# A change to a kernel

A Trainium2 kernel in Tile. Each change is traced through the code before it is run; then its result is given, and at the end why.

## The inputs

From the reference program:

~~~python
D_MODEL = 1024
BATCH = 1
SEQ = 512
DEPTH = 2
MIX_WIDTH = D_MODEL
RWKV_WIDTH = MIX_WIDTH // 2
HEAD_SIZE = 64
RWKV_HEADS = RWKV_WIDTH // HEAD_SIZE
DECAY_LORA = 64
AAA_LORA = 64
MV_LORA = 32
GATE_LORA = 128
RWKV_COLS = 3 * RWKV_WIDTH + DECAY_LORA + AAA_LORA + GATE_LORA
POOL_WIDTH = MIX_WIDTH - RWKV_WIDTH
POOL_WINDOWS = (2, 4, 8, 16)
POOL_GROUP = POOL_WIDTH // len(POOL_WINDOWS)
IN_COLS = RWKV_COLS + POOL_WIDTH
GN_EPS = 64e-5
NORM_EPS = 1e-6
N_KEYS = 128
N_EXPERTS = N_KEYS * N_KEYS
PEER_HEADS = 8
PEER_QDIM = 256
PEER_HALF = PEER_QDIM // 2
PEER_TOPK = 16
TOK_BLOCK = 128
kernel_name = "hybrid_rwkv7_pool_peer_adaln"
~~~

The reference program's inputs, by name, type and shape:

~~~text
x: float32 [1, 512, 1024]
c: float32 [1, 1024]
ada_w: float32 [2, 1024, 6144]
ada_b: float32 [2, 6144]
ln1_g: float32 [2, 1024]
w_in: float32 [2, 1024, 2304]
mu_shift: float32 [2, 1792]
w0: float32 [2, 512]
w_up: float32 [2, 64, 512]
a0: float32 [2, 512]
a_up: float32 [2, 64, 512]
g_up: float32 [2, 128, 512]
vres_down: float32 [1, 1024, 32]
vres_mu: float32 [1, 32]
vres_v0: float32 [1, 512]
vres_up: float32 [1, 32, 512]
k_k: float32 [2, 512]
k_a: float32 [2, 512]
r_k: float32 [2, 8, 64]
lnx_g: float32 [2, 512]
lnx_b: float32 [2, 512]
pool_w: float32 [2, 4, 128, 128]
pool_scale: float32 [2, 512]
w_out: float32 [2, 1024, 1024]
ln2_g: float32 [2, 1024]
peer_q: float32 [2, 1024, 2048]
peer_keys: float32 [2, 8, 2, 128, 128]
peer_u: float32 [2, 16384, 1024]
peer_v: float32 [2, 16384, 1024]
lnf_g: float32 [1024]
~~~

## The kernel

This version passes the check below. Parts that the changes do not touch are left out, as marked.

~~~python
import math
from contextlib import ExitStack
import numpy as np
import concourse.bass as bass
import concourse.tile as tile
from concourse import mybir
F32 = mybir.dt.float32
F32R = mybir.dt.float32r
F16 = mybir.dt.float16
I32 = mybir.dt.int32
U32 = mybir.dt.uint32
AF = mybir.ActivationFunctionType
ALU = mybir.AluOpType
PSUM = bass.MemoryType.PSUM
DRAM = bass.MemoryType.DRAM
P = 128
T = 512
NT = T // P
D = 1024
ND = D // P
L = 2
CH = 32
NCH = T // CH
CDEC = math.exp(-0.5)
NK = 128
TOPK = 16
NH = 8
GT = 1
TD = T - GT * P
NTD = NT - GT
SPILL = 64
GPRE = 48
NS0 = 6
GSP = 0.5
NROW = 6
AHEAD = 1
NWSP = 3
WAHEAD = 3
GSC = 4096.0
LAG = 2
S2 = 40
TB = 8
GB = 32
IG = 4
NEG = -3.0e38
NB = [TOPK // (a + 1) for a in range(TOPK)]
OFF = [sum(NB[:a]) for a in range(TOPK)]
NC = sum(NB)
VEC = [("ln1", 8), ("ln2", 8), ("adab", 48), ("mu", 14), ("vmu", 1), ("a0", 4), ("v0", 4), ("kk", 4), ("ka", 4),
       ("rk", 4), ("lng", 4), ("lnb", 4), ("psc", 4)]
VOFF = {}
_o = 0
for _n, _w in VEC:
    VOFF[_n] = (_o, _w)
    _o += _w
NVEC = _o
CONSTS = [("ident", 128), ("le", 128), ("lt", 128), ("bones", 128), ("iota", 128), ("cnt", 4 * 16), ("bmean", 128),
          ("hsel", 2), ("hmean", 2), ("one", 1)]
COFF = {}
_o = 0
for _n, _w in CONSTS:
    COFF[_n] = (_o, _w)
    _o += _w
NCONST = _o
SM_WUP, SM_AUP, SM_GUP, SM_VUP, SM_POOL = 0, 512, 1024, 512, 1536
NSM = 2048
def const_array():
# ... lines 68 to 70 left out
    c = {
# ... lines 72 to 77 left out
        "hmean": ((s // 64) == np.arange(2)[None, :]) / 64.0,
        "iota": np.broadcast_to(r[None, :], (P, P)),
        "cnt": np.broadcast_to(np.concatenate([1.0 / np.minimum(np.arange(1, 17), w) for w in (2, 4, 8, 16)])[None, :], (P, 64)),
        "bmean": ((s // 64) == (t // 64)) / 64.0,
    }
    return np.concatenate([np.asarray(c[n], np.float32) for n, _ in CONSTS], axis=1)
def body(ctx, tc, A, tap=None):
    nc = tc.nc
    V, S, G, TE = nc.vector, nc.scalar, nc.gpsimd, nc.tensor
    tap = tap or (lambda *a: None)
    pers = ctx.enter_context(tc.tile_pool(name="pers", bufs=1))
    st = ctx.enter_context(tc.tile_pool(name="st", bufs=3))
    hh = ctx.enter_context(tc.tile_pool(name="hh", bufs=16))
    s2 = ctx.enter_context(tc.tile_pool(name="s2", bufs=S2))
    pss = ctx.enter_context(tc.tile_pool(name="pss", bufs=2, space=PSUM))
    dr = ctx.enter_context(tc.tile_pool(name="dr", bufs=1, space=DRAM))
    cnt = [0]
    def nm(p):
        cnt[0] += 1
        return f"{p}{cnt[0]}"
    psp = [None]
    def bank(shape=(P, T)):
        return psp[0].tile(list(shape), F32, tag="ps", name=nm("ps"))
    def sbank(shape=(P, T)):
        return pss.tile(list(shape), F32, tag="pss", name=nm("pss"))
    def s2t(name, shape=(P, T), dt=F32):
        return s2.tile(list(shape), dt, tag="s2", name=nm(name))
    def hht(name, shape=(P, T), dt=F32R):
        return hh.tile(list(shape), dt, tag="hh", name=nm(name))
    ct = pers.tile([P, ND], F32, name="ct")
    nc.sync.dma_start(ct, A["cT"])
    sc_ = pers.tile([P, ND], F32, name="silu_c")
    S.activation(sc_, ct, AF.Sigmoid)
    V.tensor_tensor(sc_, sc_, ct, op=ALU.mult)
    const = pers.tile([P, NCONST], F32, name="const")
    nc.sync.dma_start(const, A["const"])
    def C(n):
        o, w = COFF[n]
        return const[:, o:o + w]
    ident = C("ident")
    epsn = pers.tile([P, 1], F32, name="epsn")
    V.memset(epsn, 1e-6)
    epsg = pers.tile([P, 1], F32, name="epsg")
    V.memset(epsg, 64e-5)
    vecs = []
    for l in range(L):
        v = pers.tile([P, NVEC], F32, name=f"vec{l}")
        nc.sync.dma_start(v, A["vec"][l])
        vecs.append(v)
    lnf = pers.tile([P, ND], F32, name="lnf")
    nc.sync.dma_start(lnf, A["lnf"])
    x = []
    for k in range(ND):
        x.append(s2t("x"))
        nc.sync.dma_start(x[k], A["xT"][:, k])
    mods = [pers.tile([P, 48], F32, name=f"mod{l}") for l in range(L)]
    A1 = [pers.tile([P, ND], F32, name=f"A1_{l}") for l in range(L)]
    A2 = [pers.tile([P, ND], F32, name=f"A2_{l}") for l in range(L)]
    def ada_acc(l, g, side=False, early=False):
        acc = s2t("acc")
        for q in range(4):
            w = [s2t("ada") for _ in range(2)] if early else st.tile([P, 2, T], F32, tag="raw", name=nm("raw"))
            if early:
                for kk in range(2):
                    nc.sync.dma_start(w[kk], A["ada"][l, g, q, :, kk])
            else:
                nc.sync.dma_start(w, A["ada"][l, g, q])
                w = [w[:, 0], w[:, 1]]
            for kk in range(2):
                k = 2 * q + kk
                if side:
                    S.activation(acc if k == 0 else w[kk], w[kk], AF.Copy, scale=sc_[:, k:k + 1])
                    if k > 0:
                        G.tensor_tensor(acc, acc, w[kk], op=ALU.add)
                elif k == 0:
                    V.tensor_scalar(acc, w[kk], sc_[:, 0:1], None, op0=ALU.mult)
                else:
                    V.scalar_tensor_tensor(acc, w[kk], sc_[:, k:k + 1], acc, op0=ALU.mult, op1=ALU.add)
        return acc
    def ada_mod(l, g, acc):
        pt = sbank((P, 4))
        for m in range(4):
            TE.matmul(pt[:, m:m + 1], acc[:, m * P:(m + 1) * P], C("one"), start=True, stop=True)
        o = VOFF["adab"][0]
        V.tensor_tensor(mods[l][:, 4 * g:4 * g + 4], pt, vecs[l][:, o + 4 * g:o + 4 * g + 4], op=ALU.add)
    def zipped(*lists):
        lists = [z for z in lists if z]
        n = max(len(z) for z in lists)
        done = [0] * len(lists)
        for i in range(n):
            for j, z in enumerate(lists):
                while done[j] < len(z) * (i + 1) // n:
                    z[done[j]]()
                    done[j] += 1
    def vec(l, n, i=0, w=1):
        o = VOFF[n][0]
        return vecs[l][:, o + i:o + i + w]
    def mod_scale(l, which):
        a, ln, off = (A1, "ln1", 8) if which == 1 else (A2, "ln2", 32)
        V.scalar_tensor_tensor(a[l], mods[l][:, off:off + 8], 1.0, vec(l, ln, 0, 8), op0=ALU.add, op1=ALU.mult)
    seq = []
    for l in range(L):
        seq += [(f"w_in{l}", n) for n in [12, 4, 5, 6, 7, 0, 1, 2, 3, 13] + [18] * l + [8, 9, 10, 11, 14, 15, 16, 17]]
        seq += [("w_out", l, n) for n in range(ND)]
        seq += [("peer_q", l, n) for n in range(16)]
        seq += [("uT", l, n) for n in range(NK)]
    ready, taken = [], [0]
    def split_next():
        i = len(ready)
        if i == len(seq):
            return
        src = A[seq[i][0]]
        for n in seq[i][1:]:
            src = src[n]
        raw = st.tile([P, D], F32, tag="raw", name=nm("raw"))
        nc.sync.dma_start(raw, src)
        w = st.tile([P, 2, D], F32R, tag="wsp", name=nm("wsp"), bufs=NWSP)
        S.activation(w[:, 0], raw, AF.Copy)
        (V if i % 2 else G).tensor_tensor(w[:, 1], raw, w[:, 0].bitcast(F32), op=ALU.subtract)
        ready.append(w)
    def weights(*key):
        i = taken[0]
        assert seq[i] == key, (seq[i], key)
        taken[0] += 1
        while len(ready) < min(i + WAHEAD, len(seq)):
            split_next()
        w, ready[i] = ready[i], None
        return w
    def mm3(pt, w, hs, order=range(ND)):
        n = 0
        for k in order:
            hi, lo = hs[k]
            wh, wl = w[:, 0, k * P:(k + 1) * P], w[:, 1, k * P:(k + 1) * P]
            for a, b in ((wh, hi), (wh, lo), (wl, hi)):
                TE.matmul(pt, a, b, start=(n == 0), stop=(n == 3 * ND - 1))
                n += 1
    def spread(cols, w):
        pt = bank((P, NT, P))
        if w > 1:
            ex = s2t("ex", (P, NT * w, P // w))
            S.activation(ex, cols.unsqueeze(2).to_broadcast([P, NT * w, P // w]), AF.Copy)
            ex = ex.rearrange("p a b -> p (a b)")
        for t in range(NT):
            lhs = cols[:, t:t + 1].to_broadcast([P, P]) if w == 1 else ex[:, t * P:(t + 1) * P]
            TE.matmul(pt[:, t], lhs, ident, start=True, stop=True)
        return pt.rearrange("p a b -> p (a b)")
    def rms_rstd():
        pts = [bank((P, 1)) for _ in range(NT)]
        for k in range(ND):
            sq = s2t("sq")
            S.activation(sq, x[k], AF.Square)
            for t in range(NT):
                TE.matmul(pts[t], sq[:, t * P:(t + 1) * P], C("one"), start=(k == 0), stop=(k == ND - 1))
        rs = s2t("rs", (P, NT))
        for t in range(NT):
            S.activation(rs[:, t:t + 1], pts[t], AF.Sqrt, bias=epsn, scale=1.0 / D)
        V.reciprocal(rs, rs)
        return spread(rs, 1)
    def norm_mod(scale, shift):
        rstd = rms_rstd()
        hs = []
        for k in range(ND):
            t = s2t("nt")
            V.scalar_tensor_tensor(t, x[k], scale[:, k:k + 1], rstd, op0=ALU.mult, op1=ALU.mult)
            hi, lo = hht("hi"), hht("lo")
            S.activation(hi, t, AF.Identity, bias=shift[:, k:k + 1])
            V.scalar_tensor_tensor(lo, t, shift[:, k:k + 1], hi.bitcast(F32), op0=ALU.add, op1=ALU.subtract)
            hs.append((hi, lo))
        return hs
    for g in range(4):
        ada_mod(0, g, ada_acc(0, g, early=True))
    mod_scale(0, 1)
    vfirst = dr.tile([4, P, T], F32, name="vfirst")
    gd = dr.tile([TD // GB, P, NK, GB], F32, name="gscr")
    xs = dr.tile([ND, P, T], F32, name="xs")
    def mixer(l):
        with ExitStack() as mctx:
            m = mctx.enter_context(tc.tile_pool(name=f"mix{l}", bufs=1))
            psp[0] = mctx.enter_context(tc.tile_pool(name=f"psm{l}", bufs=5, space=PSUM))
            psc = mctx.enter_context(tc.tile_pool(name=f"psc{l}", bufs=1, space=PSUM))
            ascr = dr.tile([4, 4 * NH, CH, CH], F32, name=f"ascr{l}")
            fscr = dr.tile([4, 4 * NH, CH, CH], F32, name=f"fscr{l}")
            sm = m.tile([P, NSM], F32, name="sm")
            nc.sync.dma_start(sm, A["small"][l])
            omu = m.tile([P, 15], F32, name="omu")
            o = VOFF["mu"][0]
            V.tensor_scalar(omu, vecs[l][:, o:o + 15], -1.0, 1.0, op0=ALU.mult, op1=ALU.add)
            omka = m.tile([P, 4], F32, name="omka")
            V.tensor_scalar(omka, vec(l, "ka", 0, 4), -1.0, 1.0, op0=ALU.mult, op1=ALU.add)
            Fb = m.tile([P, NH, NT, P], F32, name="Fb")
            G.memset(Fb, 0.0)
            Fi = m.tile([P, CH, CH], F32, name="Fi")
            G.memset(Fi, 0.0)
            G.memset(Fi.rearrange("p a b -> p (a b)")[:, 0:CH * CH:CH + 1], 1.0)
            def keep(n):
                return [m.tile([P, T], F32, name=f"{n}{p}") for p in range(4)]
            rt_, bv_ = keep("rt"), keep("bv")
            at_, bt_, kt_, v_ = ([None] * 4 for _ in range(4))
            PC = m.tile([P, 4, NCH], F32, name="PC")
            hs = norm_mod(A1[l], mods[l][:, 0:8])
            tap(f"h{l}", hs)
            def project(n):
                w = weights(f"w_in{l}", n)
                pt = sbank()
                mm3(pt, w, hs)
                return pt
            def shifted(n, out):
                pt = project(n)
                mi = n if n < 14 else 14
                S.activation(out, pt, AF.Identity, scale=omu[:, mi:mi + 1])
                V.scalar_tensor_tensor(out[:, 1:], pt[:, :T - 1], vec(l, "mu", mi), out[:, 1:], op0=ALU.mult, op1=ALU.add)
                return out
            def c3(z):
                return z.rearrange("p (c t) -> p c t", t=CH)
            def n3(z):
                return z.rearrange("p (n t) -> p n t", n=NT)
# ... lines 294 to 298 left out
            for t in range(NT):
# ... lines 300 to 302 left out
                S.activation(sg, pt, AF.Sigmoid)
                sig.append(sg)
            for p in range(4):
                pt = bank()
# ... lines 307 to 312 left out
            for p in range(4):
                ch = slice(p * P, (p + 1) * P)
                sq = s2t("sq")
                at_[p], kt_[p] = s2t("at"), s2t("kt")
                G.tensor_scalar(at_[p], ks[p], vec(l, "kk", p), None, op0=ALU.mult)
                G.tensor_tensor(sq, at_[p], at_[p], op=ALU.mult)
# ... lines 319 to 326 left out
                V.tensor_copy(PC[:, p], c3(Pd)[:, :, CH - 1])
                Pds.append(Pd)
            nrm = s2t("nrm", (P, 4, NT * 2))
            S.activation(nrm, nst, AF.Sqrt)
# ... lines 331 to 333 left out
            for p in range(4):
                k, a, at, Pd, Pi = ks[p], bt_[p], at_[p], Pds[p], kt_[p]
                V.tensor_tensor(at, at, spread(nrm[:, p], 2), op=ALU.mult)
                ka = s2t("ka")
                V.tensor_scalar(ka, a, vec(l, "ka", p), omka[:, p:p + 1], op0=ALU.mult, op1=ALU.add)
                V.tensor_tensor(a, a, at, op=ALU.mult)
                V.tensor_tensor(a, a, Pi, op=ALU.mult)
                V.scalar_tensor_tensor(c3(at)[:, :, 1:], c3(at)[:, :, 1:], -1.0, c3(Pd)[:, :, :CH - 1], op0=ALU.mult, op1=ALU.mult)
                V.tensor_scalar(c3(at)[:, :, 0:1], c3(at)[:, :, 0:1], -1.0, None, op0=ALU.mult)
                G.tensor_tensor(k, ka, k, op=ALU.mult)
                G.tensor_tensor(Pi, k, Pi, op=ALU.mult)
                for h in range(2):
# ... lines 346 to 348 left out
                    for t in range(NT):
                        ts_ = slice(t * P, (t + 1) * P)
                        TE.matmul(pt[:, t], at[hr, ts_], a[hr, ts_], start=True, stop=True)
                    for cc in range(4):
                        rows = slice(cc * CH, (cc + 1) * CH)
                        if h == 0:
                            S.activation(acmp[hd // 4][rows, hd % 4], pt[rows, :, rows], AF.Copy)
                        else:
                            V.tensor_copy(acmp[hd // 4][rows, hd % 4], pt[rows, :, rows])
                if p % 2 == 1:
# ... lines 359 to 362 left out
            Ai = m.tile([P, CH, CH], F32, name="Ai")
            nc.sync.dma_start(Ai, ascr.rearrange("c i t s -> (c i) t s"))
            HB = CH // 2
            pr = m.tile([P, 4, HB, HB], F32, name="prod")
# ... lines 367 to 369 left out
            def solve_row(t):
                for b in range(2):
                    o = b * HB
                    prt = pr.rearrange("p a b c -> p (a b c)")[:, b * t * t:(b + 1) * t * t].rearrange("p (a b) -> p a b", a=t)
                    V.tensor_tensor(prt, Fi[:, o:o + t, o:o + t], Ai[:, o + t:o + t + 1, o:o + t].to_broadcast([P, t, t]), op=ALU.mult)
                    V.tensor_reduce(Fi[:, o:o + t, o + t], prt, axis=mybir.AxisListType.X, op=ALU.add)
            def solve_off(q, dst, lhs, rhs):
                V.tensor_tensor(pr, lhs[:, q:q + 4].unsqueeze(2).to_broadcast([P, 4, HB, HB]), rhs.unsqueeze(1).to_broadcast([P, 4, HB, HB]), op=ALU.mult)
                V.tensor_reduce(dst[:, q:q + 4], pr, axis=mybir.AxisListType.X, op=ALU.add)
            def solve_out():
                nc.sync.dma_start(fscr.rearrange("c i t s -> (c i) t s"), Fi)
                for cc in range(4):
                    rows = slice(cc * CH, (cc + 1) * CH)
                    nc.sync.dma_start(Fb[rows, :, :, rows].rearrange("c h n t -> c (h n) t"), fscr[cc].rearrange("i c t -> c i t"))
            solve = [lambda t=t: solve_row(t) for t in range(1, HB)]
            for dst, lhs, rhs in ((zz, Fi[:, 0:HB, 0:HB], Ai[:, HB:, 0:HB]), (Fi[:, 0:HB, HB:], zz, Fi[:, HB:, HB:].rearrange("p u t -> p t u"))):
                solve += [lambda q=q, a=(dst, lhs, rhs): solve_off(q, *a) for q in range(0, HB, 4)]
            solve.append(solve_out)
            def r_tile(p):
                r = shifted(p, bv_[p])
                V.tensor_tensor(rt_[p], r, Pds[p], op=ALU.mult)
                V.scalar_tensor_tensor(r, r, vec(l, "rk", p), kps[p], op0=ALU.mult, op1=ALU.mult)
            def g_tile():
                shifted(13, gdt)
                S.activation(gdt, gdt, AF.Sigmoid)
            def lam_tile():
                vdt = shifted(18, s2t("vdt"))
                for p in range(4):
                    pt = bank()
                    TE.matmul(pt, sm[0:32, SM_VUP + p * P:SM_VUP + (p + 1) * P], vdt[0:32], start=True, stop=True)
                    lams.append(s2t("lam"))
                    S.activation(lams[p], pt, AF.Sigmoid, bias=vec(l, "v0", p))
            def v_tile(p):
                v = v_[p] = shifted(8 + p, s2t("v"))
                if l == 0:
                    nc.sync.dma_start(vfirst[p], v)
                else:
                    vf, lam = s2t("vf"), lams[p]
                    nc.sync.dma_start(vf, vfirst[p])
                    G.tensor_tensor(vf, vf, v, op=ALU.subtract)
                    G.tensor_tensor(vf, vf, lam, op=ALU.mult)
                    V.tensor_tensor(v, v, vf, op=ALU.add)
                pt = bank()
                TE.matmul(pt, C("bones"), bv_[p], start=True, stop=True)
                V.tensor_tensor(bv_[p], v, pt, op=ALU.mult)
            def pool_tile(g):
# ... lines 416 to 420 left out
                for i in range(g + 1):
                    s = 1 << i
                    acc = s2t("win")
                    S.activation(acc[:, 0:s], src[:, 0:s], AF.Copy)
                    G.tensor_tensor(acc[:, s:], src[:, s:], src[:, :T - s], op=ALU.add)
                    src = acc
                G.tensor_tensor(src[:, :w], src[:, :w], C("cnt")[:, g * 16:g * 16 + w], op=ALU.mult)
                G.tensor_tensor(src[:, :w], src[:, :w], d[:, :w], op=ALU.subtract)
                V.scalar_tensor_tensor(d[:, w:], src[:, w:], 1.0 / w, d[:, w:], op0=ALU.mult, op1=ALU.subtract)
                S.activation(d[:, :w], src[:, :w], AF.Copy)
                pin.append(d)
            lst = [lambda p=p: r_tile(p) for p in range(4)] + [g_tile] + ([lam_tile] if l > 0 else [])
            lst += [lambda p=p: v_tile(p) for p in range(4)]
            zipped(lst, solve)
            for g in range(4):
                pool_tile(g)
            ys = [None] * 8
            def pool_out(g):
                pt = psp[0].tile([P, T], F32, tag="ps", name=nm("ps"))
                TE.matmul(pt, sm[:, SM_POOL + g * P:SM_POOL + (g + 1) * P], pin[g], start=True, stop=True)
                hi, lo = hht("phi"), hht("plo")
                S.activation(hi, pt, AF.Copy, scale=vec(l, "psc", g))
                V.scalar_tensor_tensor(lo, pt, vec(l, "psc", g), hi.bitcast(F32), op0=ALU.mult, op1=ALU.subtract)
                ys[4 + g] = (hi, lo)
            nb = [0]
            def bank2(shape=(P, T)):
                nb[0] += 1
                return sbank(shape) if nb[0] % 4 == 0 else psp[0].tile(list(shape), F32, tag="ps", name=nm("ps"))
            def pair(p):
# ... lines 450 to 453 left out
                def scaled(n, src):
                    def f():
                        b = s2t(n)
                        V.tensor_tensor(c3(b), c3(src), PC[:, p].unsqueeze(2).to_broadcast([P, NCH, CH]), op=ALU.mult)
                        z[n] = b
                    return f
                def transposed(n, src, outs=None):
                    def f():
                        s_ = z[src] if isinstance(src, str) else src
                        pt = bank2((P, NT, P))
                        for t in range(NT):
                            TE.transpose(pt[:, t], s_[:, t * P:(t + 1) * P], ident)
                        if n == "AX":
                            for h in range(2):
                                z["AX", h] = q3("AX")
                                S.activation(z["AX", h][:, :, 0:64], pt[:, :, hrs[h]], AF.Copy)
                        else:
                            z[n] = q3(n)
                            S.activation(z[n], pt, AF.Copy)
                    return f
                def gram(n, h, lh, rh, mk):
                    def f():
                        pt = bank2((P, NT, P))
                        for t in range(NT):
                            ts_ = slice(t * P, (t + 1) * P)
                            TE.matmul(pt[:, t], lh[hrs[h], ts_], rh[hrs[h], ts_], start=True, stop=True)
                        z[n, h] = hht(n, (P, NT, P), F32)
                        V.tensor_tensor(z[n, h], pt, C(mk).unsqueeze(1).to_broadcast([P, NT, P]), op=ALU.mult)
                    return f
                def xm(h):
                    def f():
                        px = bank2((P, NT, 64))
                        for t in range(NT):
                            TE.matmul(px[:, t], z["ak", h][:, t], z["vT"][:, t, hrs[h]], start=True, stop=True)
                        S.activation(z["AX", h][:, :, 64:128], px, AF.Copy)
                    return f
                def wu(h):
                    def f():
                        if h == 0:
                            z["W"], z["U"] = q3("W"), q3("U")
                        pw = bank2((P, NT, P))
                        for t in range(NT):
                            TE.matmul(pw[:, t], Fb[:, 2 * p + h, t], z["AX", h][:, t], start=True, stop=True)
                        S.activation(z["W"][:, :, hrs[h]], pw[:, :, 0:64], AF.Copy)
                        S.activation(z["U"][:, :, hrs[h]], pw[:, :, 64:128], AF.Copy)
                    return f
                def rhat():
                    pr = bank2((P, NT, P))
                    for h in range(2):
                        for t in range(NT):
                            TE.matmul(pr[hrs[h], t], z["W"][:, t, hrs[h]], z["rb", h][:, t], start=True, stop=True)
                    V.tensor_tensor(n3(rt), pr, n3(rt), op=ALU.add)
                def gmat(cc):
                    def f():
                        rows = slice(cc * CH, (cc + 1) * CH)
                        pg = bank2((P, NT, P))
                        for t in range(NT):
                            TE.matmul(pg[:, t], z["W"][rows, t], z["bT"][rows, t], start=True, stop=True, tile_position=(cc * CH, 0))
                        z["G", cc] = q3("G")
                        V.tensor_tensor(z["G", cc], pg, C("bones").unsqueeze(1).to_broadcast([P, NT, P]), op=ALU.mult)
                    return f
                def hmat(cc):
                    def f():
                        rows = slice(cc * CH, (cc + 1) * CH)
                        ph = bank2((P, NT, 64))
                        for t in range(NT):
                            for h in range(2):
                                hr = hrs[h]
                                TE.matmul(ph[hr, t], z["bT"][rows, t, hr], z["U"][rows, t, hr], start=True, stop=False, tile_position=(cc * CH, h * 64))
                                TE.matmul(ph[hr, t], z["kT"][rows, t, hr], z["vT"][rows, t, hr], start=False, stop=True, tile_position=(cc * CH, h * 64))
                        if cc % 2 == 0:
                            z["H", cc // 2] = s2t("H", (P, 2, NT, 64))
                        S.activation(z["H", cc // 2][:, cc % 2], ph, AF.Copy)
                    return f
                def ypart():
                    py = bank2((P, NT, P))
                    for h in range(2):
                        for t in range(NT):
                            TE.matmul(py[hrs[h], t], z["U"][:, t, hrs[h]], z["rb", h][:, t], start=True, stop=False)
                            TE.matmul(py[hrs[h], t], z["vT"][:, t, hrs[h]], z["rkm", h][:, t], start=False, stop=True)
                    z["y"] = s2t("y")
                    S.activation(n3(z["y"]), py, AF.Copy)
                blocks = [scaled("bb", bt), scaled("kb", kt), transposed("vT", v), gram("ak", 0, kt, at, "lt"), gram("ak", 1, kt, at, "lt"),
                          transposed("AX", at), transposed("bT", "bb"), transposed("kT", "kb"), xm(0), xm(1),
                          gram("rb", 0, bt, rt, "le"), gram("rb", 1, bt, rt, "le"), wu(0), wu(1),
                          gram("rkm", 0, kt, rt, "le"), gram("rkm", 1, kt, rt, "le"),
                          gmat(0), hmat(0), gmat(1), hmat(1), gmat(2), hmat(2), gmat(3), hmat(3), rhat, ypart]
                def chain(c):
                    def f():
                        if c == 0:
                            z["M"] = [s2t("M", (P, 8, 64)) for _ in range(2)]
                            S.activation(z["M"][0][:, 1], z["H", 0][:, 0, 0], AF.Copy)
                            return
                        M = lambda i: z["M"][i // 8][:, i % 8]
                        hc = z["H", (c % 4) // 2][:, c % 2, c // 4]
                        pm = psc.tile([P, 64], F32, tag="psc", name=nm("psc"))
                        TE.matmul(pm, z["G", c % 4][:, c // 4], M(c), start=True, stop=True)
                        V.scalar_tensor_tensor(hc, M(c), PC[:, p, c:c + 1], hc, op0=ALU.mult, op1=ALU.add)
                        V.tensor_tensor(M(c + 1), hc, pm, op=ALU.add)
                    return f
                def yout():
                    y = z["y"]
                    py = bank2((P, NCH, CH))
                    V.memset(z["M"][0][:, 0], 0.0)
                    for h in range(2):
                        for c in range(NCH):
                            TE.matmul(py[hrs[h], c], z["M"][c // 8][hrs[h], c % 8], rt[hrs[h], c * CH:(c + 1) * CH], start=True, stop=True)
                    V.tensor_tensor(c3(y), c3(y), py, op=ALU.add)
                    tap(f"y{l}_{p}", y)
                def gn1():
# ... lines 564 to 576 left out
                def gn2():
                    y = z["y"]
                    V.tensor_tensor(y, y, spread(z["rs"], 2), op=ALU.mult)
                    V.scalar_tensor_tensor(y, y, vec(l, "lng", p), bv_[p], op0=ALU.mult, op1=ALU.add)
                    pt = bank2()
                    TE.matmul(pt, sm[:, SM_GUP + p * P:SM_GUP + (p + 1) * P], gdt, start=True, stop=True)
                    V.scalar_tensor_tensor(y, y, vec(l, "lnb", p), pt, op0=ALU.add, op1=ALU.mult)
                    hi, lo = hht("yhi"), hht("ylo")
                    S.activation(hi, y, AF.Copy)
                    V.tensor_tensor(lo, y, hi.bitcast(F32), op=ALU.subtract)
                    tap(f"yr{l}_{p}", y)
                    ys[p] = (hi, lo)
                return blocks, [chain(c) for c in range(NCH - 1)], [yout, gn1, gn2]
            ada = []
            if l == 0:
                accs = {}
                def ada_step(i, todo):
                    if i > 0:
                        ada_mod(*todo[i - 1], accs.pop(i - 1))
                    if i < len(todo):
                        accs[i] = ada_acc(*todo[i], side=i % 2 == 0)
                todo = [(0, g) for g in range(4, 10)]
                ada = [lambda i=i: ada_step(i, todo) for i in range(len(todo) + 1)]
            pt_ = [pair(p) for p in range(4)]
            n = len(ada) // 3
            zipped(pt_[0][0])
            zipped(pt_[1][0], pt_[0][1], ada[:n])
            zipped(pt_[2][0], pt_[1][1], pt_[0][2], ada[n:2 * n])
            zipped(pt_[3][0], pt_[2][1], pt_[1][2], ada[2 * n:])
            zipped(pt_[3][1], pt_[2][2], [lambda g=g: pool_out(g) for g in range(4)])
            zipped(pt_[3][2])
            if l == 0:
                mod_scale(0, 2)
            for n in range(ND):
                w = weights("w_out", l, n)
                xr = s2t("x")
                nc.sync.dma_start(xr, A["xT"][:, n] if l == 0 else xs[n])
                pt = sbank()
                mm3(pt, w, ys, (4, 5, 6, 7, 0, 1, 2, 3))
                V.scalar_tensor_tensor(xr, pt, mods[l][:, 16 + n:17 + n], xr, op0=ALU.mult, op1=ALU.add)
                x[n] = xr
            tap(f"x1_{l}", x)
    def peer(l):
        with ExitStack() as pctx:
            m = pctx.enter_context(tc.tile_pool(name=f"peer{l}", bufs=1))
            psp[0] = pctx.enter_context(tc.tile_pool(name=f"psp{l}", bufs=6, space=PSUM))
            hs = norm_mod(A2[l], mods[l][:, 24:32])
            hd = [(hi[:, P:], lo[:, P:]) for hi, lo in hs]
            hx = m.tile([P, D], F32, name="hx")
            sel = {n: m.tile([P, TD], F16, name=f"sel{n}") for n in ("i", "j", "g1", "g2")}
            gx = m.tile([P, P], F32, name="gx")
            ex = m.tile([P, P], I32, name="ex")
            dots = m.tile([P, P], F32, name="dots")
            wx = m.tile([P, P], F32, name="wx")
            gespill = dr.tile([SPILL, P, TD], F32, name=f"gespill{l}")
            last = {}
            def s_chunk(c):
                w = weights("uT", l, c)
                pt = sbank((P, TD))
                mm3(pt, w, hd)
                return pt
            held = []
            def s_spill():
                if held:
                    c, pt = held.pop()
                    ge = s2t("ge", (P, TD))
                    S.activation(ge, pt, AF.Gelu)
                    nc.sync.dma_start(gespill[c], ge)
            def s_ahead(c):
                pt = s_chunk(c)
                s_spill()
                held.append((c, pt))
            rows, rpool = {}, [None, 0]
            def gather_load(n):
                rows[n] = rpool[0].tile([P, D], F32, tag="row", name=nm("row"), bufs=rpool[1])
                G.indirect_dma_start(out=rows[n], out_offset=None, in_=A["u" if n < P else "v"],
                                     in_offset=bass.IndirectOffsetOnAxis(ap=ex[:, n % P:n % P + 1], axis=0))
            def gather_use(n, ox=None):
                e, row = n % P, rows.pop(n)
                if n < P:
                    V.scalar_tensor_tensor(row, row, 1.0, hx, op0=ALU.mult, op1=ALU.mult, accum_out=dots[:, e:e + 1])
                    if e % 32 == 31:
                        es = slice(e - 31, e + 1)
                        S.activation(wx[:, es], dots[:, es], AF.Gelu)
                        V.tensor_tensor(wx[:, es], wx[:, es], gx[:, es], op=ALU.mult)
                elif e == 0:
                    V.tensor_scalar(ox, row, wx[:, 0:1], None, op0=ALU.mult)
                else:
                    V.scalar_tensor_tensor(ox, row, wx[:, e:e + 1], ox, op0=ALU.mult, op1=ALU.add)
            def gather_step(n):
                if n < GPRE:
                    gather_load(n)
                if n > 0:
                    gather_use(n - 1)
            def upto(c):
                if c < 0:
                    return GPRE
                if c >= NK:
                    return 2 * P
                if c < SPILL:
                    return GPRE + int(GSP * (c + 1))
                g0 = GPRE + int(GSP * SPILL)
                return g0 + (2 * P - g0) * (c + 1 - SPILL) // (NK - SPILL)
            with ExitStack() as rctx:
                rt = rctx.enter_context(tc.tile_pool(name=f"route{l}", bufs=1))
                rpool[:] = rt, 3
                SV = [s2t("SV", (P, NH, 2, TOPK)) for _ in range(NT)]
                SF = [s2t("SF", (P, NH, 2, TOPK)) for _ in range(NT)]
                iot = rt.tile([P, NK, TB], F16, name="iot")
                G.tensor_copy(iot, C("iota").unsqueeze(2).to_broadcast([P, NK, TB]))
                keys = []
                for q in range(4):
                    kq = s2t("keys", (P, 4, P))
                    nc.sync.dma_start(kq, A["keysT"][l, :, q * 4:(q + 1) * 4])
                    keys.append(kq)
                def top16(vals, pos, src):
                    V.max(vals[..., 0:8], src)
                    V.max_index(pos[..., 0:8], vals[..., 0:8], src)
                    w = s2t("tw", (P, src.shape[-1]))
                    V.match_replace(w, vals[..., 0:8], src, NEG)
                    V.max(vals[..., 8:16], w)
                    V.max_index(pos[..., 8:16], vals[..., 8:16], w)
                queries = []
                def project_q(hp):
                    pt = sbank()
                    mm3(pt, weights("peer_q", l, hp), hs)
                    qT = s2t("qT")
                    S.activation(qT, pt, AF.Copy)
                    queries.append((hp, qT))
                def score():
                    hp, qT = queries.pop(0)
                    pt = bank((P, NT, NK))
                    for t in range(NT):
                        TE.matmul(pt[:, t], qT[:, t * P:(t + 1) * P], keys[hp // 4][:, hp % 4], start=True, stop=True)
                    sc = s2t("sc", (P, NT, NK))
                    S.activation(sc, pt, AF.Copy)
                    si = s2t("si", (P, NT, TOPK), U32)
                    for t in range(NT):
                        top16(SV[t][:, hp // 2, hp % 2], si[:, t], sc[:, t])
                    for t in range(NT):
                        V.tensor_copy(SF[t][:, hp // 2, hp % 2], si[:, t])
                def hx_half(q):
                    pt = bank((P, 4, P))
                    for kq in range(4):
                        k = q * 4 + kq
                        hf = s2t("hf", (P, P))
                        G.tensor_tensor(hf, hs[k][0][:, 0:P].bitcast(F32), hs[k][1][:, 0:P].bitcast(F32), op=ALU.add)
                        TE.transpose(pt[:, kq], hf, ident)
                    S.activation(hx[:, q * T:(q + 1) * T], pt.rearrange("p a b -> p (a b)"), AF.Copy)
                def route(t):
                    z = {}
                    junk = s2t("junk", (P, NC))
                    def cands():
                        z["cv"], z["id"] = s2t("cv", (P, NH, NC)), s2t("cid", (P, NH, NC))
                        z["r"] = s2t("r", (P, 4, NH, TOPK))
                        V.tensor_scalar(SF[t][:, :, 0], SF[t][:, :, 0], float(NK), None, op0=ALU.mult)
                        for src, dst in ((SV[t], z["cv"]), (SF[t], z["id"])):
                            z0, z1 = src[:, :, 0], src[:, :, 1]
                            for a in range(8):
                                V.tensor_tensor(dst[:, :, OFF[a]:OFF[a] + NB[a]], z1[:, :, 0:NB[a]],
                                                z0[:, :, a:a + 1].to_broadcast([P, NH, NB[a]]), op=ALU.add)
                            V.tensor_tensor(dst[:, :, OFF[8]:NC], z0[:, :, 8:16], z1[:, :, 0:1].to_broadcast([P, NH, 8]), op=ALU.add)
                    def pick(h):
                        CV, CP, CF, EF = (z["r"][:, q, h] for q in range(4))
                        top16(CV, CP.bitcast(U32), z["cv"][:, h])
                        V.tensor_copy(CF, CP.bitcast(U32))
                        for k in range(TOPK):
                            V.scalar_tensor_tensor(junk, C("iota")[:, 0:NC], CF[:, k:k + 1], z["id"][:, h], op0=ALU.is_equal, op1=ALU.mult,
                                                   accum_out=EF[:, k:k + 1])
                    def gates():
                        CV, EF = z["r"][:, 0], z["r"][:, 3]
                        EI = s2t("EI", (P, 3, P), I32)
                        V.tensor_copy(EI[:, 0], EF.rearrange("p a b -> p (a b)"))
                        mx = s2t("mx", (P, NH, 1))
                        V.tensor_copy(mx, CV[:, :, 0:1])
                        V.tensor_tensor(CV, CV, mx.to_broadcast([P, NH, TOPK]), op=ALU.subtract)
                        S.activation(CV, CV, AF.Exp)
                        if t == 0:
                            V.tensor_scalar(ex, EI[:, 0], float(l * NK * NK), None, op0=ALU.add)
                        else:
                            V.tensor_scalar(EI[:, 1], EI[:, 0], 7, None, op0=ALU.logical_shift_right)
                            V.tensor_scalar(EI[:, 2], EI[:, 0], NK - 1, None, op0=ALU.bitwise_and)
                            z["ij"] = s2t("ijf", (P, 2, P))
                            V.tensor_copy(z["ij"], EI[:, 1:3])
                        V.tensor_reduce(mx, CV, axis=mybir.AxisListType.X, op=ALU.add)
                        V.reciprocal(mx, mx)
                        dst = gx.rearrange("p (a b) -> p a b", a=NH) if t == 0 else CV
                        V.tensor_tensor(dst, CV, mx.to_broadcast([P, NH, TOPK]), op=ALU.mult)
                    def spread_sel():
                        if t == 0:
                            return
                        pt = bank((P, 3, P))
                        for q, src in enumerate((z["ij"][:, 0], z["ij"][:, 1], z["r"][:, 0].rearrange("p a b -> p (a b)"))):
                            TE.transpose(pt[:, q], src, ident)
                        ts_ = slice((t - 1) * P, t * P)
                        V.tensor_copy(sel["i"][:, ts_], pt[:, 0])
                        V.tensor_copy(sel["j"][:, ts_], pt[:, 1])
                        gT = s2t("gT", (P, P))
                        V.tensor_scalar(gT, pt[:, 2], GSC, None, op0=ALU.mult)
                        V.tensor_copy(sel["g1"][:, ts_], gT)
                        V.tensor_tensor(gT, gT, sel["g1"][:, ts_], op=ALU.subtract)
                        V.tensor_copy(sel["g2"][:, ts_], gT)
                    return [cands] + [lambda h=h: pick(h) for h in range(NH)] + [gates], spread_sel
                gbs, ohr, pend = {}, [], []
                def onehot(b):
                    if not ohr:
                        ohr.extend([[s2t("oh", (P, NK, TB), F16) for _ in range(4)] for _ in range(3)])
                    oj, oi, x1, x2 = ohr[b % 3]
                    t0 = b * TB
                    def bc(n):
                        return sel[n][:, t0:t0 + TB].unsqueeze(1).to_broadcast([P, NK, TB])
                    V.tensor_tensor(oi, iot, bc("i"), op=ALU.is_equal)
                    G.tensor_tensor(x2, oi, bc("g2"), op=ALU.mult)
                    V.tensor_tensor(x1, oi, bc("g1"), op=ALU.mult)
                    V.tensor_tensor(oj, iot, bc("j"), op=ALU.is_equal)
                    onehot_mm()
                    pend.append(b)
                def onehot_mm():
                    if not pend:
                        return
                    b = pend.pop()
                    oj, oi, x1, x2 = ohr[b % 3]
                    t0 = b * TB
                    if t0 % GB == 0:
                        gbs[0] = rt.tile([P, NK, GB], F32, tag="gb", name=nm("gb"), bufs=2)
                    gb = gbs[0]
                    for t4 in range(TB // 4):
                        pt = bank((P, 4, NK))
                        for tt in range(4):
                            for q, xg in enumerate((x1, x2)):
                                TE.matmul(pt[:, tt], oj[:, :, t4 * 4 + tt], xg[:, :, t4 * 4 + tt], start=(q == 0), stop=(q == 1))
                        o = t0 % GB + t4 * 4
                        S.activation(gb[:, :, o:o + 4].rearrange("p i t -> p t i"), pt, AF.Copy, scale=1.0 / GSC)
                    if t0 % GB == GB - TB:
                        nc.sync.dma_start(gd[t0 // GB], gb)
                for hp in range(16):
                    project_q(hp)
                    if hp > 0:
                        score()
                    if hp in (4, 8):
                        hx_half(hp // 4 - 1)
                r = [route(t) for t in range(NT)]
                main = [score] + r[0][0] + r[1][0] + [r[1][1]]
                for t in range(1, NT):
                    oh = [lambda b=b: onehot(b) for b in range((t - 1) * P // TB, t * P // TB)]
                    nx = r[t + 1][0] + [r[t + 1][1]] if t + 1 < NT else []
                    for i in range(len(oh)):
                        main.append(oh[i])
                        if nx:
                            main.append(nx.pop(0))
                    main += nx
                main.append(onehot_mm)
                sl = [lambda c=c: s_ahead(c) for c in range(SPILL)]
                gs = [lambda n=n: gather_step(n) for n in range(GPRE + 1)] if GPRE else []
                zipped(main[:11], sl[:NS0])
                zipped(main[11:], sl[NS0:], gs)
                s_spill()
            dp = pctx.enter_context(tc.tile_pool(name=f"dense{l}", bufs=1))
            rpool[:] = dp, NROW
            acc = [[bank() for _ in range(2)] for _ in range(NTD)]
            ox = dp.tile([P, D], F32, name="ox")
            NG = TD // GB
            g8 = [None, None]
            adas = []
            wgr = [[s2t("wg", (P, TD), F32R) for _ in range(2)] for _ in range(3)]
            vvr = [[[s2t("vv", (P, T), F32R) for _ in range(2)] for _ in range(2)] for _ in range(3)]
            ger = [s2t("ge", (P, TD)) for _ in range(4)]
            def front(c):
                if c % IG == 0:
                    for q in range(2):
                        g8[q] = dp.tile([P, NG // 2, IG, GB], F32, tag="g8", name=nm("g8"), bufs=3)
                        nc.sync.dma_start(g8[q], gd[q * NG // 2:(q + 1) * NG // 2, :, c:c + IG].rearrange("th j i t -> j th i t"))
                if l == 0 and c % 8 == 4 and c // 8 < 14:
                    todo = [(0, 10), (0, 11)] + [(1, g) for g in range(12)]
                    adas.append((*todo[c // 8], ada_acc(*todo[c // 8])))
                if c % 8 == 6 and adas:
                    ada_mod(*adas.pop())
                    if c // 8 == 13:
                        mod_scale(1, 1)
                        mod_scale(1, 2)
                if c < SPILL:
                    ge = ger[c % 4]
                    nc.sync.dma_start(ge, gespill[c])
                else:
                    ge = ger[c % 4]
                    S.activation(ge, s_chunk(c), AF.Gelu)
                for q in range(2):
                    gq = ge[:, q * TD // 2:(q + 1) * TD // 2].rearrange("p (a b) -> p a b", b=GB)
                    V.tensor_tensor(gq, gq, g8[q][:, :, c % IG], op=ALU.mult)
# ... lines 866 to 868 left out
            def values(c):
                raw = st.tile([P, D], F32, tag="raw", name=nm("raw"))
                nc.sync.dma_start(raw, A["v"][l * NK * NK + c * NK:l * NK * NK + (c + 1) * NK])
                vv = vvr[c % 3]
                vlo = [None, None]
                for q in range(2):
                    S.activation(vv[0][q], raw[:, q * T:(q + 1) * T], AF.Copy)
                    vlo[q] = (V, G)[q].tensor_tensor(vv[1][q], raw[:, q * T:(q + 1) * T], vv[0][q].bitcast(F32), op=ALU.subtract)
                return vlo
            def gathers(c, vlo):
                with tc.issue_after(vlo[1].ins):
                    for n in range(upto(c - 1), upto(c)):
                        gather_load(n)
                with tc.issue_after(vlo[0].ins):
                    for n in range(max(GPRE, upto(c - 1) - LAG), upto(c) - LAG):
                        gather_use(n, ox)
            def back(c):
                wg, vv = wgr[c % 3], vvr[c % 3]
                for t in range(NTD):
                    ts_ = slice(t * P, (t + 1) * P)
                    for a, b in ((0, 0), (0, 1), (1, 0)):
                        for d2 in range(2):
                            TE.matmul(acc[t][d2], wg[a][:, ts_], vv[b][d2], start=(c == 0 and a == 0 and b == 0), stop=(c == NK - 1 and a == 1))
# ... lines 892 to 902 left out
            for t in range(NTD):
                o = [s2t("o") for _ in range(2)]
                S.activation(o[0], acc[t][0], AF.Copy)
                V.tensor_copy(o[1], acc[t][1])
                outs.append(o)
            for n in range(ND):
                pt = bank((P, NT, P))
                for t in range(NT):
                    TE.transpose(pt[:, t], outs[t][n // 4][:, (n % 4) * P:(n % 4 + 1) * P], ident)
                V.scalar_tensor_tensor(x[n], pt.rearrange("p a b -> p (a b)"), mods[l][:, 40 + n:41 + n], x[n], op0=ALU.mult, op1=ALU.add)
                if l + 1 < L:
                    nc.sync.dma_start(xs[n], x[n])
# ... lines 915 to 918 left out
    psp[0] = ctx.enter_context(tc.tile_pool(name="psf", bufs=6, space=PSUM))
# ... lines 920 to 924 left out
def lay_out(i):
    f = lambda n: np.asarray(i[n])
    tiles = lambda w: np.ascontiguousarray(w.reshape(ND, P, -1, P).transpose(2, 1, 0, 3).reshape(-1, P, ND * P))
    cols = lambda v: v.reshape(-1, P).T
    a = {"const": const_array()}
    a["xT"] = f("x")[0].T.reshape(ND, P, T).transpose(1, 0, 2)
# ... lines 931 to 934 left out
    for l in range(L):
# ... lines 936 to 946 left out
        if l > 0:
            vmu[:32] = f("vres_mu")[l - 1]
            v0 = f("vres_v0")[l - 1]
            s[0:32, SM_VUP:SM_VUP + T] = f("vres_up")[l - 1]
            w = np.concatenate([w, f("vres_down")[l - 1], np.zeros((D, P - 32), np.float32)], axis=1)
        d["vmu"], d["v0"] = vmu, v0
        vec.append(np.concatenate([cols(d[n]) for n, _ in VEC], axis=1))
        small.append(s)
        a[f"w_in{l}"] = tiles(w)
    a["vec"], a["small"] = np.stack(vec), np.stack(small)
# ... lines 957 to 963 left out
def kernel(**inputs):
# ... lines 965 to 968 left out
    aps = {n: nc.dram_tensor(n, a.shape, mybir.dt.from_np(a.dtype), kind="ExternalInput").ap() for n, a in arrays.items()}
    aps["out"] = nc.dram_tensor("out", (P, ND, T), F32, kind="ExternalOutput").ap()
# ... lines 971 to 977 left out
~~~

## The check

Each version is built for the chip and then run in the instruction-level simulator with its race detector on. The run must end, and the outputs must be finite and agree with the reference within bounds. A version can fail by a data race, a semaphore race, a deadlock, NaN or inf, wrong values, a read of memory that it has not written, or a refusal by the build. The simulator fills memory that was never written with NaN and refuses most reads of bytes that still belong to an earlier tile. Tile gives a tile its slot at its first write; tiles of one tag take their slots in the order in which the code first writes them, while other ready work may be reordered; a deadlock over slots is found when the kernel is built.

## Change 1, to the kernel above

~~~diff
--- before.py
+++ after.py
@@ -30,7 +30,7 @@
 NTD = NT - GT
 SPILL = 64
 GPRE = 48
-NS0 = 6
+WC, WP, WG, WT, WO = 3.0, 2.8, 3.0, 1.0, 1.9
 GSP = 0.5
 NROW = 6
 AHEAD = 1
@@ -167,6 +167,15 @@
         for i in range(n):
             for j, z in enumerate(lists):
                 while done[j] < len(z) * (i + 1) // n:
+                    z[done[j]]()
+                    done[j] += 1
+    def blend(main, *lists):
+        total, done, at = sum(w for w, _ in main), [0] * len(lists), 0.0
+        for w, f in main:
+            f()
+            at += w
+            for j, z in enumerate(lists):
+                while done[j] < int(len(z) * at / total + 1e-6):
                     z[done[j]]()
                     done[j] += 1
     def vec(l, n, i=0, w=1):
@@ -725,7 +734,6 @@
                     S.activation(hx[:, q * T:(q + 1) * T], pt.rearrange("p a b -> p (a b)"), AF.Copy)
                 def route(t):
                     z = {}
-                    junk = s2t("junk", (P, NC))
                     def cands():
                         z["cv"], z["id"] = s2t("cv", (P, NH, NC)), s2t("cid", (P, NH, NC))
                         z["r"] = s2t("r", (P, 4, NH, TOPK))
@@ -736,14 +744,24 @@
                                 V.tensor_tensor(dst[:, :, OFF[a]:OFF[a] + NB[a]], z1[:, :, 0:NB[a]],
                                                 z0[:, :, a:a + 1].to_broadcast([P, NH, NB[a]]), op=ALU.add)
                             V.tensor_tensor(dst[:, :, OFF[8]:NC], z0[:, :, 8:16], z1[:, :, 0:1].to_broadcast([P, NH, 8]), op=ALU.add)
+                    late = []
+                    def settle():
+                        for h, q, eq in late:
+                            V.tensor_reduce(z["r"][:, 3, h, q:q + 8], eq, axis=mybir.AxisListType.X, op=ALU.add)
+                        late.clear()
                     def pick(h):
-                        CV, CP, CF, EF = (z["r"][:, q, h] for q in range(4))
+                        CV, CP, CF = (z["r"][:, q, h] for q in range(3))
                         top16(CV, CP.bitcast(U32), z["cv"][:, h])
                         V.tensor_copy(CF, CP.bitcast(U32))
-                        for k in range(TOPK):
-                            V.scalar_tensor_tensor(junk, C("iota")[:, 0:NC], CF[:, k:k + 1], z["id"][:, h], op0=ALU.is_equal, op1=ALU.mult,
-                                                   accum_out=EF[:, k:k + 1])
+                        settle()
+                        for q in range(0, TOPK, 8):
+                            eq = s2t("eq", (P, 8, NC))
+                            V.tensor_tensor(eq, C("iota")[:, 0:NC].unsqueeze(1).to_broadcast([P, 8, NC]),
+                                            CF[:, q:q + 8].unsqueeze(2).to_broadcast([P, 8, NC]), op=ALU.is_equal)
+                            G.tensor_tensor(eq, eq, z["id"][:, h].unsqueeze(1).to_broadcast([P, 8, NC]), op=ALU.mult)
+                            late.append((h, q, eq))
                     def gates():
+                        settle()
                         CV, EF = z["r"][:, 0], z["r"][:, 3]
                         EI = s2t("EI", (P, 3, P), I32)
                         V.tensor_copy(EI[:, 0], EF.rearrange("p a b -> p (a b)"))
@@ -815,21 +833,27 @@
                         score()
                     if hp in (4, 8):
                         hx_half(hp // 4 - 1)
-                r = [route(t) for t in range(NT)]
-                main = [score] + r[0][0] + r[1][0] + [r[1][1]]
+                def steps(t):
+                    a, b = route(t)
+                    return [(WC, a[0])] + [(WP, f) for f in a[1:-1]] + [(WG, a[-1]), (WT, b)]
+                steps0 = [(WP, score)] + steps(0)
+                main = steps0 + steps(1)
                 for t in range(1, NT):
-                    oh = [lambda b=b: onehot(b) for b in range((t - 1) * P // TB, t * P // TB)]
-                    nx = r[t + 1][0] + [r[t + 1][1]] if t + 1 < NT else []
+                    oh = [(WO, lambda b=b: onehot(b)) for b in range((t - 1) * P // TB, t * P // TB)]
+                    nx = steps(t + 1) if t + 1 < NT else []
                     for i in range(len(oh)):
                         main.append(oh[i])
                         if nx:
                             main.append(nx.pop(0))
                     main += nx
-                main.append(onehot_mm)
+                main.append((0.5, onehot_mm))
                 sl = [lambda c=c: s_ahead(c) for c in range(SPILL)]
                 gs = [lambda n=n: gather_step(n) for n in range(GPRE + 1)] if GPRE else []
-                zipped(main[:11], sl[:NS0])
-                zipped(main[11:], sl[NS0:], gs)
+                n0 = len(steps0)
+                w0, w1 = sum(w for w, _ in main[:n0]), sum(w for w, _ in main[n0:])
+                n1 = round(len(sl) * w0 / (w0 + w1))
+                blend(main[:n0], sl[:n1])
+                blend(main[n0:], sl[n1:], gs)
                 s_spill()
             dp = pctx.enter_context(tc.tile_pool(name=f"dense{l}", bufs=1))
             rpool[:] = dp, NROW
~~~

### Trace

1. The hunks in order.
 - Constants: `NS0` goes; `WC, WP, WG, WT, WO` arrive as host floats.
 - `blend` is added beside `zipped`; it only orders host calls.
 - `route`: the `junk` tile (tag "s2") goes.
 - `pick`: 16 `scalar_tensor_tensor` calls with `accum_out` become, per 8 ranks, a VectorE `is_equal`, a GpSimd multiply and a later VectorE reduce. New "s2" tile `eq` of `(P, 8, NC)`, list `late`, function `settle`. `gates` calls `settle` first.
 - Schedule: `steps(t)` builds weighted pairs, routes are made lazily, `spread_sel` of tile 0 is included, and `blend` replaces both `zipped` calls on `main`.

2. Sizes of `eq`. `NB` is 16, 8, 5, 4, 3, 2, 2, 2 and eight ones, so `NC` = 50. One `eq` has 8 × 50 × 4 = 1600 bytes per partition. The "s2" slots already hold `(P, T)` fp32 at 2048 bytes, so the slot size does not grow.

3. Shapes and engine legality.
 - `C("iota")[:, 0:NC].unsqueeze(1)` is [P,1,50] broadcast to [P,8,50].
 - `CF[:, q:q + 8].unsqueeze(2)` is [P,8,1] broadcast to the same shape.
 - `z["id"][:, h].unsqueeze(1)` is [P,1,50] broadcast likewise.
 - The reduce over X takes [P,8,50] to [P,8], and `z["r"][:, 3, h, q:q + 8]` is [P,8].
 - All operands are fp32 in SBUF starting at partition 0. The Trainium skill bars GpSimd from PSUM, and its VectorE hang needs two SBUF inputs in different quadrants; neither applies here.
 - The in-place multiply reads and writes each element at its own place, and `id` is another tile.

4. Is every byte of EF written before it is read? EF is `z["r"][:, 3]`, once filled by `accum_out`.
 - `pick(0)`: `late` is empty, so `settle` does nothing; two entries (0,0) and (0,8) are appended.
 - `pick(1)`: `settle` reduces both entries of h=0, clears the list, then appends (1,0) and (1,8).
 - `pick(7)`: `settle` reduces h=6 and appends h=7.
 - `gates`: `settle()` is its first line, before `V.tensor_copy(EI[:, 0], EF...)`.
 Sixteen reduces cover 8 heads × 16 ranks. The order VectorE compare, GpSimd multiply, VectorE reduce is a chain through one tile, and Tile places those semaphores.

5. Is the value the same? For rank k, `eq[k, n]` is 1 where n equals the position and 0 elsewhere, times `id[n]`; the sum over 50 holds one nonzero term. Ids are integers at most 127·128 + 127 = 16383, exact in fp32. `cands` writes `id` columns 0 to 49: a = 0..7 fill 42 columns, and `OFF[8]:NC` fills the last 8. Hence no unwritten NaN is multiplied by zero. `CF` is copied from `CP` just before the compare. Does `gates` spoil anything still owed? It changes plane 0 only after `settle`, and `late` reads no plane-0 bytes.

6. `late` is created inside `route(t)`, so each token tile has its own list. Interleaving with `onehot` cannot mix entries. `spread_sel` reads `z["ij"]` and plane 0, both set in `gates`, which precedes it in `steps(t)`. For t=0 it returns before touching `z["ij"]`, which t=0 never makes.

7. Could the longer life of `eq` exhaust the 40 "s2" slots and lock the build?
 - First part: x takes 8, SV 4, SF 4, keys 4, which is 20; at the last score `qT`, `sc`, `si`, `tw` make 24. Keys end with that score.
 - During picks of t=0: x 8, SV 3, SF 3, which is 14, + `cv`, `cid`, `r` = 17. At `tw` the previous two `eq` are still live, and `settle` frees them before the next pair: about 20, plus `ge`.
 - One-hot part: x 8, `ohr` 12, remaining SV and SF at most 4, giving 24; the next route's `cv`, `cid`, `r` give 27, two `eq` and `tw` 30, `ge` 31.
 - `gates`: `EI`, `mx`, `ijf` add three where `eq` and `tw` leave.
 The four `junk` tiles no longer take slots. The peak stays well below 40. Also, each `eq` is released by a `settle` whose prerequisites stand earlier in the code than the following pair's first write; only `tw` of the next pick comes between, and it finds a free slot.

8. Does `blend` run every item? With w0 = 2.8 + 3 + 8·2.8 + 3 + 1 = 32.2 and w1 = 3·29.4 + 48·1.9 + 0.5 = 179.9, `n1` = round(64·32.2/212.1) = round(9.72) = 10.
 First call: after the score step at/total = 0.087, int(0.87) = 0 chunks; a middle trip, the sixth step, has at = 17.0, int(5.28) = 5; last trip at/total is 1 up to rounding, and the 1e-6 makes int(10.000001) = 10.
 Second call: 54 chunks and 49 gather steps; the last trip gives 54 and 49. Rounding cannot exceed the length either, as the excess is about 1e-6.

9. Are cross-list dependencies kept?
 - `gather_load` reads `ex`, written by `gates` of t=0. `steps0` has 1 + 12 − 1 entries: score, `cands`, 8 picks, `gates`, `spread_sel`, i.e. 12, all before the call that carries `gs`.
 - `gx` and `hx` are also ready: `gates` and the `hp` loop precede.
 - The `weights` assert demands "peer_q" then "uT" 0..63 in order; the `hp` loop ends first, and `sl` is consumed in order.
 - `rows` has 3 buffers: step n loads n and then uses n−1, so at most two are live. Steps run in order even several per trip.
 - `held` keeps one of two "pss" banks; `main` uses `bank`, tag "ps", so `s_ahead` is the sole "pss" user there. The final `s_spill` still follows.

10. One-hot order. `main = steps0 + steps(1)`, then for t=1 sixteen one-hots interleave with the 12 entries of `steps(2)`; `spread_sel` of t=2 falls after the twelfth one-hot, before block 16 reads that part of `sel`. For t=3 `nx` is empty. `main.append((0.5, onehot_mm))` flushes block 47 and fits the tuple form. The `b=b` defaults bind correctly. `route(t + 1)` is called when `main` is built, but its closures run only later and now write no tile before `cands`.

11. Names: `NS0` and `junk` have no other use in the printed lines; `CF` and `CP` remain bound by `range(3)`. The omitted lines in `front` and after `back` cannot be checked for `NS0`, though it served only the replaced calls in what is printed.

12. Weighing. No race, unwritten read, slot shortage or shape error emerged. The riskiest new access is the deferred reduce into EF for h=7, read at once by `gates`; the `settle()` on the first line of `gates` closes it. The forecast is a pass, with residual doubt on builder treatment of the new broadcast operands and slot scheduling.

Verdict before the run: it passes the check (chance of passing: 90 in 100).

### Result

The version passed the check.

## Why change 1 passed

A near version read memory that it had not written, or went out of bounds:

~~~text
RuntimeError: Attempt to read data for sbuf tensor ex_3397 (id: 431) accessed memory that's potentially conflicting with
  - sm_250 (line 269, 
~~~

From that version to this one:

~~~diff
--- before.py
+++ after.py
@@ -837,5 +837,6 @@
                     a, b = route(t)
                     return [(WC, a[0])] + [(WP, f) for f in a[1:-1]] + [(WG, a[-1]), (WT, b)]
-                main = [(WP, score)] + steps(0) + steps(1)
+                steps0 = [(WP, score)] + steps(0)
+                main = steps0 + steps(1)
                 for t in range(1, NT):
                     oh = [(WO, lambda b=b: onehot(b)) for b in range((t - 1) * P // TB, t * P // TB)]
@@ -849,5 +850,9 @@
                 sl = [lambda c=c: s_ahead(c) for c in range(SPILL)]
                 gs = [lambda n=n: gather_step(n) for n in range(GPRE + 1)] if GPRE else []
-                blend(main, sl, gs)
+                n0 = len(steps0)
+                w0, w1 = sum(w for w, _ in main[:n0]), sum(w for w, _ in main[n0:])
+                n1 = round(len(sl) * w0 / (w0 + w1))
+                blend(main[:n0], sl[:n1])
+                blend(main[n0:], sl[n1:], gs)
                 s_spill()
             dp = pctx.enter_context(tc.tile_pool(name=f"dense{l}", bufs=1))
~~~

The easiest break is the order between the gather loads and the index tile they read. `gather_load` takes its offsets from `ex[:, n % P:n % P + 1]`, and `ex` is first written in `gates` of tile 0 by `V.tensor_scalar(ex, EI[:, 0], ...)`. Tile can only order a read after a write that the code has already issued. The passing form keeps this: `steps0` holds score, `cands`, eight picks, `gates` and `spread_sel`, `blend(main[:n0], sl[:n1])` carries no `gs`, and the gathers enter only in `blend(main[n0:], sl[n1:], gs)`.

The near version called `blend(main, sl, gs)`. By hand, with total weight 212.1, `cands` ends at 5.8, and int(49 × 5.8 / 212.1) = 1, so `gather_load(0)` precedes `gates`. After the eighth pick, at 28.2, the count is 6, so six loads read `ex` with no writer before them. The message names exactly this: a read of `ex_3397` in bytes conflicting with `sm_250`, likely the mixer's `sm` whose place `ex` took. The unwritten-read rule comes from the check and the message. The old kernel was protected by `zipped(main[:11], sl[:NS0])`, whose eleven entries end with `gates`.

The near version on a chip is not run.

The trace in hindsight. The forecast was right, and step 9 decided it by placing `gates` of tile 0 before the call that carries `gs`; step 12 ranked the `settle` read as riskier, though the near run failed on `ex`.

Step 10 is false twice. "the 12 entries of `steps(2)`": `steps(2)` has 11, namely `cands`, eight picks, `gates` and `spread_sel`. "after the twelfth one-hot": it follows the eleventh. Its conclusion, before block 16, still holds. Step 7 is false where it says that "only `tw` of the next pick comes between": `blend` also runs `s_ahead` between picks, and its `s_spill` writes a `ge` there, though the same step counts that `ge` in its slot totals.

The weights, 32.2, 179.9, `n1` = 10, and 54 and 49 items recount correctly. The pass settles the doubts of step 12 over broadcast operands and slots for the build and simulator. Step 11 left `NS0` open in omitted lines; the build ran, so no executed line misses it.

To carry over. When a scheduler of interleaved host calls is replaced, find for each list moved in the interleaving the first call that reads a tile, and count whether the call that first writes that tile has been issued by then.
